# A change to a kernel

A Trainium2 kernel in raw Bass. Each change is traced through the code before it is run; then its result is given, and at the end why.

## The inputs

From the reference program:

~~~python
D_MODEL = 1024
BATCH = 1
SEQ = 512
DEPTH = 1
DEC_BATCH = 8
DEC_SEQ = 1
PAST_LEN = 2048
PAGE_SIZE = 128
RET_HEADS = 4
RET_DK = 128
RET_DV = 128
RET_WIDTH = RET_HEADS * RET_DV
RET_CHUNK = 128
ROPE_BASE = 10000.0
DIFF_HEADS = 4
DIFF_DH = 64
DIFF_DV = 2 * DIFF_DH
DIFF_WIDTH = DIFF_HEADS * DIFF_DV
DIFF_SCALE = DIFF_DH ** -0.5
Q_BLOCK = 128
MIX_WIDTH = RET_WIDTH + DIFF_WIDTH
IN_SIZES = (RET_HEADS * RET_DK, RET_HEADS * RET_DK, RET_WIDTH, RET_WIDTH,
            DIFF_HEADS * 2 * DIFF_DH, DIFF_HEADS * 2 * DIFF_DH, DIFF_WIDTH)
IN_WIDTH = sum(IN_SIZES)
IN_SPLITS = tuple(int(v) for v in np.cumsum(IN_SIZES)[:-1])
N_BUCKETS = 32
MAX_DISTANCE = 128
MEM_LEN = 256
MEM_HEADS = 4
MEM_DH = D_MODEL // MEM_HEADS
PEER_HEADS = 8
N_KEYS = 128
N_EXPERTS = N_KEYS * N_KEYS
PEER_TOPK = 16
PEER_DQ = 256
PEER_DHALF = PEER_DQ // 2
PEER_BLOCK = 128
PEER_V_SCALE = 0.2
EPS = 1e-6
NEG_INF = -1e30
kernel_name = "hybrid_retention_diffattn_peer_step"
~~~

The reference program's inputs, by name, type and shape:

~~~text
x_prompt: float32 [1, 512, 1024]
x_sample: float32 [8, 1, 1024]
mem_prompt: float32 [1, 256, 1024]
cache_diff_k: float32 [1, 160, 128, 4, 2, 64]
cache_diff_v: float32 [1, 160, 128, 4, 128]
page_table: int32 [8, 16]
state_ret: float32 [1, 8, 4, 128, 128]
cache_mem_k: float32 [1, 8, 256, 4, 256]
cache_mem_v: float32 [1, 8, 256, 4, 256]
g_mix: float32 [1, 1024]
w_in: float32 [1, 1024, 3584]
w_out: float32 [1, 1024, 1024]
lam_q1: float32 [1, 64]
lam_k1: float32 [1, 64]
lam_q2: float32 [1, 64]
lam_k2: float32 [1, 64]
rel_bias: float32 [32, 4]
g_cross: float32 [1, 1024]
g_mem: float32 [1, 1024]
w_mq: float32 [1, 1024, 1024]
w_mk: float32 [1, 1024, 1024]
w_mv: float32 [1, 1024, 1024]
w_mo: float32 [1, 1024, 1024]
g_ffn: float32 [1, 1024]
w_pq: float32 [1, 1024, 2048]
sub_keys: float32 [1, 8, 2, 128, 128]
peer_u: float32 [1, 16384, 1024]
peer_v: float32 [1, 16384, 1024]
g_final: float32 [1024]
~~~

## The kernel

This version passes the check below. Parts that the changes do not touch are left out, as marked.

~~~python
from contextlib import ExitStack
import math
import numpy as np
import concourse.bass as bass
from concourse import mybir
F32 = mybir.dt.float32
U32 = mybir.dt.uint32
I32 = mybir.dt.int32
ALU = mybir.AluOpType
ACT = mybir.ActivationFunctionType
AX = mybir.AxisListType
P = 128
D = 1024
KD = D // P
SEQ = 512
NBLK = SEQ // P
DB = 8
NB = NBLK + 1
SMP = NBLK
ROWS = [P] * NBLK + [DB]
# ... lines 21 to 23 left out
H = 4
# ... lines 25 to 134 left out
    out, uses, last, count = {}, [0] * 17, [None] * 17, {"u": 0, "v": 0}
# ... lines 136 to 169 left out
WTILES = ([("w_in", 512 * c, k) for c, k in ((4, "dq"), (5, "dk"), (6, "dv"))]
          + [("w_mk", 512 * i, "mem") for i in range(2)] + [("w_mv", 512 * i, "mem") for i in range(2)]
          + [("w_in", 512 * c, k) for c, k in ((3, "rg"), (0, "rq"), (1, "rk"), (2, "rv"))]
          + [(name, 512 * i, kind + str(g)) for g in range(len(GROUPS))
             for name, kind, n in (("w_out", "mix", 2), ("w_mq", "mq", 2), ("w_mo", "mo", 2), ("w_pq", "pq", 4))
             for i in range(n)])
X_ORDER = (SMP, 0, 1, 2, 3)
JOBS = [(t, u) for t, (_, _, k) in enumerate(WTILES) if k[0:2] != "pq"
        for u in (range(NMEM) if k == "mem" else GROUPS[int(k[-1])] if k[-1] in "012" else X_ORDER if k == "dq" else range(NB))]
BY_DVE = ("rq", "rk", "mix0", "mo0", "mix1", "mo1", "mix2", "mo2")
def job_kind(j):
    return WTILES[JOBS[j][0]][2]
def first_job(kind):
    return next(j for j in range(len(JOBS)) if job_kind(j) == kind)
def taken_by(j):
    dve = job_kind(j) in BY_DVE
    return dve, sum((job_kind(i) in BY_DVE) == dve for i in range(j + 1))
TILES = ([(kind, b, g) for kind in ("k", "v") for b in range(DB) for g in range(GRP)] )
TILE_BY_DVE = ("k",)
MTILES = [(kind, b) for kind in ("mk", "mv") for b in range(DB)]
def first_tile(kind):
    return next(t for t, w in enumerate(WTILES) if w[2] == kind)
# ... lines 192 to 198 stand in the diff
        if kind == "v" and b >= LATE:
            slot = (GRP * (b - LATE) + g) % RING
        else:
            slot = (b * GRP + g) % 4 if kind == "v" else (b * GRP + g) % RING
        out.append((slot, uses[slot], last[slot]))
        uses[slot] += 1
        last[slot] = n
    return out
TILE_SLOT = plan_tiles()
def tile_used(n):
    dve = TILES[n][0] in TILE_BY_DVE
    past_states = not dve and n - DB * GRP >= GRP * LATE + LATE_FIRST
    return dve, sum((TILES[i][0] in TILE_BY_DVE) == dve for i in range(n + 1)) + (DB if past_states else 0)
SEMS = """smp_scores_taken mtile_in0 mtile_in1 ident_loaded sq_saved const_loaded small_loaded mem_loaded x_loaded
        gains_loaded w_loaded0 w_loaded1 tile_in0 tile_in1 tile_in2 tile_used_dve tile_used_pe ss_cleared
        sumsq_done inv_done rstd_done xn_ready turned xt_done job_ready job_taken_dve job_taken_act vstep astep
        mem_stored0 mem_stored1 mem_stored2 mem_stored3 new_kv_stored lam_sums lam_exp line_ps line_row
        line_stored toe_loaded past_ps past_ready kvidx_ready rows_turned rowsT_done scores_ready sc_biased
        nmax_ready exp_done w_ready wmat_turned wT_ready av_done dif_taken srow_saved s_scored colmax_turned
        maxbc_ready sexp_done esum_ready z_ready coef_ready pv_done om_ready dif_row_ready rqd_ready ret_scores
        ret_sc_ready ret_out ret_state ret_rows rqm_ready kexp_ready outer_ready ns_ready state_stored hsq_ready
        hrstd_done mix_ready x_again done_stored final_ready mkr_loaded mkr_turned mkT_done mv_loaded cs_ready
# ... lines 221 to 226 left out
        tile_in3 largest_ready clargest_ready x_in_ps ns_stored states_loaded""".split()
def build(nc, x_prompt, x_sample, mem_prompt, cache_diff_k, cache_diff_v, page_table, state_ret, cache_mem_k,
# ... lines 229 to 232 left out
    with ExitStack() as ctx:
        A = ctx.enter_context(nc.sbuf_tensor("arena", [P, SBW], F32))
        PS = ctx.enter_context(nc.psum_tensor("ps", [P, 8, 512], F32))
# ... lines 236 to 260 left out
        DV = at("r2", 0, 2560).rearrange("p (b d) -> p b d", b=NB)
        RK = at("r2", 2560, 2560).rearrange("p (b d) -> p b d", b=NB)
        RQ, RV, RKEY = RK, RK, DV
        RG = at("r2", 5120, 2560).rearrange("p (b d) -> p b d", b=NB)
        QR = at("r2", 0, NB * D).rearrange("p (b d) -> p b d", b=NB)
# ... lines 266 to 268 left out
        S = at("s", 0, 1024)
# ... lines 270 to 290 left out
        SQ = [at("t", 0, 1536), at("toe", 0, 1536)]
# ... lines 292 to 324 left out
        TURN = 7
        N_MIX = {0: TURN}
# ... lines 327 to 329 left out
        for g, blocks in enumerate(GROUPS):
            for name in ("cross", "q", "o", "ffn"):
                for b in blocks:
                    N_EV[name, b] = n
                    n += 1
                    for m in ASIDE.get((name, b), ()):
                        N_MIX[m] = n
# ... lines 337 to 349 left out
        new_states = ring_values + LATE_FIRST + DB
# ... lines 351 to 443 left out
        def _(sp):
            m = mem_prompt.rearrange("b (u p) d -> p (b u) d", p=P)
            sp.dma_start(X0[:, NMEM:NMEM + NBLK, :], x_prompt.rearrange("b (u p) d -> p (b u) d", p=P)).then_inc(s["x_loaded"], 16)
# ... lines 447 to 449 left out
            for t, (name, c0, kind) in enumerate(WTILES):
# ... lines 451 to 461 left out
                if kind == "mq0" and c0 == 0:
                    sp.wait_ge(s["ret_out"], NBLK)
# ... lines 464 to 469 left out
                    sp.wait_ge(s["tile_used_pe"], ring_values)
                    sp.dma_start(MKR, mk_p.rearrange("l b (u p) h d -> p (l b u) (h d)", p=P)).then_inc(s["mkr_loaded"], 16)
                    sp.dma_start(MV, mv_p.rearrange("l b (u p) h d -> p (l b u) (h d)", p=P)).then_inc(s["mv_loaded"], 16)
                if kind in ("mq1", "mq2") and c0 == 0:
                    sp.wait_ge(s["xn_ready"], TURN + 2 * FIRST_OF[int(kind[2])])
                    sp.dma_start(G, g_cross[0].partition_broadcast(P)).then_inc(s["gains_loaded"], 16)
                if kind in ("mo0", "mo1", "mo2") and c0 == 0:
# ... lines 477 to 479 left out
                if kind == f"pq{LAST}" and c0 == 0:
                    for n, (mkind, b) in enumerate(MTILES):
# ... lines 482 to 484 left out
                        elif n == 1:
                            sp.wait_ge(s["cs_ready"], NBLK)
# ... lines 487 to 489 left out
                if kind == "pq0" and c0 == 0:
                    sp.wait_ge(s["co_taken"], 1)
                    sp.dma_start(SKR, sub_keys[0].rearrange("h c k d -> k (h c) d")).then_inc(s["sk_loaded"], 16)
                if kind == "pq0" and c0 == 1024:
                    sp.wait_ge(s["tile_used_pe"], all_values)
                    sp.dma_start(HR[:, 1:NBLK, :], x_prompt.rearrange("b (u p) d -> p (b u) d", p=P)[:, 1:NBLK, :]).then_inc(s["x_again"], 16)
# ... lines 496 to 503 left out
                sp.dma_start(W[t % 2], w[:, :, c0:c0 + 512]).then_inc((s["w_loaded0"], s["w_loaded1"])[t % 2], 16)
            sp.wait_ge(s["xn_ready"], TURN + 2 * NB)
            sp.dma_start(G, g_final.partition_broadcast(P)).then_inc(s["gains_loaded"], 16)
            for i, b in enumerate((0, 1, 2, SMP, 3)):
                sp.wait_ge(s["final_ready"], i + 1)
                if b == SMP:
                    sp.dma_start(y_sample.rearrange("b t d -> (b t) d"), QR[0:DB, b, :]).then_inc(s["done_stored"], 16)
                else:
                    sp.dma_start(yp[b], QR[:, b, :]).then_inc(s["done_stored"], 16)
            sp.wait_ge(s["done_stored"], 16 * NB)
        @block.gpsimd
        def _(pool):
            pool.wait_ge(s["kvidx_ready"], 1)
            for n, (kind, b, g) in enumerate(TILES):
# ... lines 518 to 527 left out
                elif before is not None:
                    dve, c = tile_used(before)
                    pool.wait_ge(s["tile_used_dve"] if dve else s["tile_used_pe"], c)
# ... lines 531 to 536 left out
                if n == DB * GRP + LATE * GRP:
                    pool.wait_ge(s["job_ready"], first_job("rv") + NB)
# ... lines 539 to 541 left out
                    for i in range(DB):
                        pool.dma_start(NEW_STATE[i], state_ret[0, i].rearrange("h d e -> d h e")).then_inc(s["states_loaded"], 16)
                    pool.wait_ge(s["ret_out"], NBLK)
# ... lines 545 to 550 left out
            pool.wait_ge(s["turned"], N_MIX[3] + 1)
# ... lines 552 to 574 left out
        def _(act):
# ... lines 576 to 591 left out
            def xt_copy(n, dst, r):
                act.wait_ge(s["turned"], n + 1)
                act.copy(dst, turn_banks(n).rearrange("p (k t) -> p k t", k=KD)[:, :, 0:r]).then_inc(s["xt_done"], 1)
            def xt_block(n, b):
                xt_copy(n, XT[:, :, P * b:P * b + ROWS[b]], ROWS[b])
            def job_rows(j):
                return P if job_kind(j) == "mem" else ROWS[JOBS[j][1]]
            def take(j, dst):
                act.wait_ge(s["job_ready"], j + 1)
                func = ACT.Silu if job_kind(j) == "rg" else ACT.Copy
                if job_rows(j) == P:
                    act.activation(dst, PS[:, PSUM_JOB + j % 2, :], func).then_inc(s["job_taken_act"], 1)
                    return
                for q in range(4):
                    last = act.activation(dst[:, P * q:P * q + P], PS[32 * q:32 * q + DB, PSUM_JOB + j % 2, P * q:P * q + P], func)
                last.then_inc(s["job_taken_act"], 1)
            act.wait_ge(s["x_loaded"], 32)
            sumsq(0, [(NMEM + b, ROWS[b], X0[0:ROWS[b], NMEM + b, :]) for b in range(NB)], PS[:, 0:2, :].rearrange("p a c -> p (a c)"))
            for n, b in enumerate(X_ORDER):
                xt_block(n, b)
            take(first_job("dq"), RK[0:DB, SMP, :])
# ... lines 613 to 620 left out
            def take_extra(j):
                t, u = JOBS[j]
                if job_kind(j) == "rg":
                    take(j, RG[0:ROWS[u], u, :])
                    return
                name, c0, _ = WTILES[t]
# ... lines 627 to 629 left out
                take(j, MSTAGE[i % 4])
                taken(j)
                act.dma_start(mem_out[name][u][:, c0:c0 + 512], MSTAGE[i % 4]).then_inc(mem_stored[i % 4], 16)
# ... lines 633 to 635 left out
            for h in range(H):
                take(first_job("dq") + 1 + h, DQT[:, h, 0:SEQ])
            for u in range(NMEM):
                xt_copy(NB + u, XTM[:, :, P * u:P * u + P], P)
            for kind, dst, outp, outs in (("dk", RG, kp_out, ks_out), ("dv", DV, vp_out, vs_out)):
                for b in range(NB):
                    j = first_job(kind) + b
                    take(j, dst[0:ROWS[b], b, :])
                    taken(j)
                    act.dma_start(outs if b == SMP else outp[b], dst[0:ROWS[b], b, :]).then_inc(s["new_kv_stored"], 16)
# ... lines 646 to 657 left out
            for st in range(NBLK * H + 2):
                if st < NBLK * H:
# ... lines 660 to 668 left out
                if 1 <= st <= NBLK * H:
# ... lines 670 to 672 left out
                    if q >= 2:
                        act.wait_ge(s["av_done"], q - 1)
                    act.copy(WT[q % 2][:, 0:n], PS[:, 6, 0:n]).then_inc(s["wT_ready"], 1)
                if st >= 2:
                    q = st - 2
                    if q % H == H - 1:
                        act.wait_ge(s["av_done"], q + 1)
                        act.copy(DIF[:, q // H, :], PS[:, 7, :]).then_inc(s["dif_taken"], 1)
            act.wait_ge(s["s_scored"], 1)
            act.activation(S, S, ACT.Exp).then_inc(s["sexp_done"], 1)
            act.wait_ge(s["s_scored"], 2)
            act.activation(sself_e[0:DB], sself_e[0:DB], ACT.Exp).then_inc(s["sexp_done"], 1)
            act.wait_ge(s["rowsT_done"], 2 * NB)
            for b in range(NB):
                take(first_job("rv") + b, RV[0:ROWS[b], b, :])
            act.wait_ge(s["ret_state"], NBLK)
            act.dma_start(state_p[0, 0].rearrange("h d e -> d h e"), STATE.rearrange("p (h e) -> p h e", h=H)
                          ).then_inc(s["state_stored"], 16)
            def head_sqrt(n, b0, b1, c0=0, c1=2 * H):
                act.wait_ge(s["hsq_ready"], n + 1)
# ... lines 693 to 699 stand in the diff
            def weight_gelu(b):
                act.wait_ge(s["u_used"], used_through("u", b))
                act.activation(DOTS, DOTS, ACT.Gelu).then_inc(s["gelu_done"], 1)
            def x_to_ps(b):
                act.copy(x_copy(b), QR[:, b, :]).then_inc(s["x_in_ps"], 1)
            def keep_weights(b):
                act.wait_ge(s["w_turned"], b + 1)
                link(act.copy(WTS, PS[:, 7 if b < 2 else 4, P:2 * P]))
            def spread(b, n):
                if n >= 2 or b:
                    act.wait_ge(s["v_used"], used_before("v", b, CHUNK * max(n - 1, 0)))
                act.copy(WX[n % 2].rearrange("p (j c) -> p j c", j=4)[:, :, 30:64:33],
                         WTS.rearrange("p (j c) -> p j c", j=4)[:, :, 2 * n:2 * n + 2]).then_inc(s["wx_ready"], 1)
            def expert_step(g, place):
                b, (h0, h1) = V_STEPS.get((g, *place), (0, (0, 0)))
                if (g, *place) == SUM_PLACE:
                    act.wait_ge(s["y_ready"], 1)
                    x_to_ps(1)
                for c in range(2):
                    if (g, *place) == GELU_PLACE[c]:
# ... lines 720 to 724 left out
                    if h % 2 == 0 and h < 2 * (NSEL // CHUNK) - 2:
                        spread(b, h // 2 + 1)
            def keep_sample_scores(x):
                act.wait_ge(s["rs_ready"], NSUB * LAST + x + 1)
                act.copy(SSC[0:DB, NK * x:NK * x + NK], PS[0:DB, 2 * (x % 2) + 1, 0:NK]).then_inc(s["smp_scores_taken"], 1)
            def gate_exp(b):
                act.wait_ge(s["gate_arg"], PICKS.index(b) + 1)
                act.activation(GATE[0:ROWS[b], b, :], GATE[0:ROWS[b], b, :], ACT.Exp).then_inc(s["gate_exp_done"], 1)
            for g, blocks in enumerate(GROUPS):
                prompt = [b for b in blocks if b != SMP]
                if g == 1:
                    act.wait_ge(s["xn_ready"], TURN + 2)
                    act.wait_ge(s["dif_row_ready"], DB + 1)
                    x_to_ps(0)
                for i in range(2 * len(blocks)):
                    expert_step(g, ("mix", i))
                expert_step(g, ("norm", 0))
                act.wait_ge(s["job_taken_dve"], taken_by(first_job(f"mq{g}") - 1)[1])
                sumsq(2 + 2 * g, h_rows(blocks), junk)
# ... lines 744 to 758 stand in the diff
                        act.wait_ge(s["ns_ready"], i + 1)
                        act.dma_start(state_s[0, i].rearrange("h d e -> d h e"), NEW_STATE[i]).then_inc(s["ns_stored"], 16)
                for b in blocks:
                    xt_block(N_EV["q", b], b)
                for st in prompt + [prompt[-1] + 1]:
                    if st in prompt:
                        act.wait_ge(s["cmax_ready"], st + 1)
                        if st >= 2:
                            act.wait_ge(s["ce_turned"], st - 1)
                        for h in range(H):
                            z = H * (st % 2) + h
                            last = act.activation(CE[st % 2][:, h, :], PS[:, 2 * (st % 2) + h // 2, MEM * (h % 2):MEM * (h % 2) + MEM],
                                                  ACT.Exp, bias=cneg[:, z:z + 1], scale=MSCALE, accum_out=csum[:, z:z + 1])
                        last.then_inc(s["cexp_done"], 1)
                    if st > prompt[0]:
                        q = st - 1
                        act.wait_ge(s["ce_turned"], q + 1)
                        if q >= 2:
                            act.wait_ge(s["co_ready"], q - 1)
# ... lines 778 to 786 left out
                if g == 0:
                    act.wait_ge(s["ns_stored"], 16 * DB)
                    head_sqrt(2, SMP, NB, 0, H)
                for b in blocks:
                    xt_block(N_EV["o", b], b)
                if g == 0:
                    xt_block(N_MIX[2], 2)
# ... lines 794 to 799 left out
                if g == 0:
                    xt_block(N_MIX[3], 3)
                for b in blocks:
                    xt_block(N_EV["ffn", b], b)
                tokens = sum(ROWS[b] for b in blocks)
# ... lines 805 to 843 left out
        def _(dve):
# ... lines 845 to 865 left out
            for n, b in enumerate(X_ORDER):
                if n >= 2:
                    dve.wait_ge(s["turned"], n - 1)
                normed(0, NMEM + b, ROWS[b], X0[0:ROWS[b], NMEM + b, :], G, XN[n % 2]).then_inc(s["xn_ready"], 1)
# ... lines 870 to 889 left out
            def rows_t(e, dst):
                b = e % NB
                r = ROWS[b]
# ... lines 893 to 919 left out
            def rotary(j, dst, tq, scratch):
                b = JOBS[j][1]
                r = ROWS[b]
# ... lines 923 to 936 left out
                tt(d4[:, :, 1, :], a4[:, :, 1, :], c4[:, :, 0, :], ALU.add).then_inc(s["ret_rows"], 1)
            def turned_row(kind, b, dst, tq, scratch=(ROT_A, ROT_B)):
                if kind == "rk" or b:
                    dve.wait_ge(s["ret_rows"], b + NB * (kind == "rk"))
                rotary(first_job(kind) + b, dst, tq, scratch)
            for st in range(NBLK * H + 1):
# ... lines 943 to 948 left out
                if st < NBLK * H:
# ... lines 950 to 973 left out
            dve.wait_ge(s["w_ready"], NBLK * H)
            dve.wait_ge(s["wmat_turned"], NBLK * H)
            for b in range(NBLK * H - first_rq, NB):
                turned_row("rq", b, RQ, 0)
            dve.wait_ge(s["new_kv_stored"], 16 * NSTORES)
            dve.wait_ge(s["av_done"], NBLK * H)
            for b in range(NB):
                rows_t(NB + b, DQT)
            turned_row("rk", 0, RKEY, 2)
            turned_row("rk", 1, RKEY, 2)
            dve.wait_ge(s["tile_used_dve"], DB * GRP)
            dve.wait_ge(s["ret_rows"], NB + 2)
# ... lines 986 to 1009 left out
            for b in (2, 3):
                turned_row("rk", b, RKEY, 2)
# ... lines 1012 to 1014 left out
            turned_row("rk", SMP, RKEY, 2)
# ... lines 1016 to 1028 left out
            def retention_decay(i):
# ... lines 1030 to 1033 left out
                tt(RKD.rearrange("p (h d) -> p h d", h=H), RKEY[:, i, :].rearrange("p (h d) -> p h d", h=H),
# ... lines 1035 to 1037 left out
            def retention_state(i):
                dve.wait_ge(s["rqd_ready"], i + 1)
                dve.wait_ge(s["ret_out"], i + 1)
                dve.tensor_copy(RKEY[:, i, :], PS[:, 2, :])
# ... lines 1042 to 1066 left out
            def head_norm(n, b0, b1, squares):
                r, w = ROWS[b0], 512 * (b1 - b0)
                for sq, src in zip(squares, (RKEY, DIF)):
                    last = tt(sq[0:r, 0:w].rearrange("p (b d) -> p b d", b=b1 - b0), src[0:r, b0:b1, :], src[0:r, b0:b1, :], ALU.mult)
                link(last)
                for i, sq in enumerate(squares):
                    last = dve.tensor_reduce(hss[0:r, b0:b1, H * i:H * i + H],
                                             sq[0:r, 0:w].rearrange("p (b h d) -> p b h d", b=b1 - b0, h=H), AX.X, ALU.add)
                link(last)
                part = hss[:, b0:b1, :]
                link(dve.tensor_scalar(part, part, 1.0 / P, EPS, ALU.mult, ALU.add))
                dve.reciprocal(part, part).then_inc(s["hsq_ready"], 1)
                dve.wait_ge(s["hrstd_done"], n + 1)
                link(dve.tensor_scalar(hss[:, b0:b1, H:2 * H], hss[:, b0:b1, H:2 * H], 1.0 - LAM_INIT, None, ALU.mult))
                for b in range(b0, b1):
                    def heads(x):
                        return x[0:r, b, :].rearrange("p (h d) -> p h d", h=H)
                    link(tt(heads(RKEY), heads(RKEY), hss[0:r, b, 0:H].unsqueeze(2).broadcast_to([r, H, P]), ALU.mult))
                    tt(RKEY[0:r, b, :], RKEY[0:r, b, :], RG[0:r, b, :], ALU.mult)
                    tt(heads(DIF), heads(DIF), hss[0:r, b, H:2 * H].unsqueeze(2).broadcast_to([r, H, P]), ALU.mult
                       ).then_inc(s["mix_ready"], 1)
            def sample_half(n, half, square):
                src = (RKEY, DIF)[half][0:DB, SMP, :]
# ... lines 1090 to 1107 left out
            def state_rows_laid():
                dve.wait_ge(s["job_taken_act"], taken_by(first_job("rv") + SMP)[1])
                dve.memset(KEYS4, 0.0)
                link(dve.memset(VALUES4, 0.0))
                for h in range(H):
                    dve.tensor_copy(KEYS4[32 * h:32 * h + DB, :], RKEY[0:DB, SMP, P * h:P * h + P])
                    last = dve.tensor_copy(VALUES4[32 * h:32 * h + DB, P * h:P * h + P], RV[0:DB, SMP, P * h:P * h + P])
                link(last)
                one_key(0)
                one_key(1)
            def new_state(b):
                if 1 <= b < DB - 1:
                    one_key(b + 1)
                st = NEW_STATE[b]
                link(tt(st, st, gam4, ALU.mult))
                dve.wait_ge(s["outer_ready"], b + 1)
                tt(st, st, PS[:, b % 2, :].rearrange("p (h e) -> p h e", h=H), ALU.add).then_inc(s["ns_ready"], 1)
            for b in range(LATE):
                value_sums(b)
                if b < NBLK:
                    if b:
                        retention_decay(b)
# ... lines 1130 to 1136 stand in the diff
                    c0, r = WTILES[t][1], ROWS[b]
                    dve.wait_ge(s["job_ready"], j + 1)
                    wide = 512 if r == P else P
                    for q in range(512 // wide):
                        h = HR[0:r, b, c0 + P * q:c0 + P * q + wide]
                        last = tt(h, h, PS[32 * q:32 * q + r, PSUM_JOB + j % 2, P * q:P * q + wide], ALU.add)
                    last.then_inc(s["job_taken_dve"], 1)
                    expert_step(g, (kind, i))
            def dot_products(b, k0, k1):
                if k0 < k1:
                    dve.wait_ge(s["x_in_ps"], b + 1)
                for k in range(k0, k1):
                    row = row_landed(dve, "u", b, k)
                    dve.tensor_tensor_reduce(row, row, x_copy(b), 1.0, 0.0, ALU.mult, ALU.add,
                                             DOTS[:, k:k + 1]).then_inc(s["u_used"], 1)
            def row_weights(b):
                dve.wait_ge(s["gelu_done"], PICKS.index(b) + 1)
                tt(GATE[:, b, :], GATE[:, b, :], DOTS, ALU.mult).then_inc(s["weight_ready"], 1)
            def expert_step(g, place):
                b, rows = U_STEPS.get((g, *place), (0, (0, 0)))
# ... lines 1157 to 1163 left out
            def add_expert_rows(b):
                banks = 0 if b == SMP else 6
                r = ROWS[b]
# ... lines 1167 to 1188 left out
            def select_heads(b, h0):
                r = ROWS[b]
# ... lines 1191 to 1244 left out
            def gate_args(b):
                r = ROWS[b]
# ... lines 1247 to 1249 left out
            def gates(b):
                r = ROWS[b]
                gate3 = GATE[0:r, b, :].rearrange("p (h k) -> p h k", h=PH)
                dve.wait_ge(s["gate_exp_done"], PICKS.index(b) + 1)
                link(dve.tensor_reduce(bsum[0:r], gate3, AX.X, ALU.add))
                link(dve.reciprocal(bsum[0:r], bsum[0:r]))
                tt(gate3, gate3, bsum[0:r].unsqueeze(2).broadcast_to([r, PH, TOPK]), ALU.mult).then_inc(s["gates_done"], 1)
                dve.wait_ge(s["gates_done"], PICKS.index(b) + 1)
            for g, blocks in enumerate(GROUPS):
                prompt = [b for b in blocks if b != SMP]
                if g == 0:
                    dve.wait_ge(s["state_stored"], 16)
                dve.wait_ge(s["x_again"], 16 if g == 0 else 48)
                residual("mix", g)
                invert(2 + 2 * g)
                dve.wait_ge(s["gains_loaded"], 16 * (2 + 2 * g))
                for i, b in enumerate(blocks):
                    if i >= 2:
                        dve.wait_ge(s["turned"], N_EV["cross", b] - 1)
                    normed(2 + 2 * g, b, ROWS[b], HR[0:ROWS[b], b, :], G, XN[i % 2]).then_inc(s["xn_ready"], 1)
# ... lines 1270 to 1289 stand in the diff
                    if st in prompt:
                        z = slice(H * (st % 2), H * (st % 2) + H)
                        dve.wait_ge(s["cs_ready"], st + 1)
                        link(dve.tensor_reduce(cneg[:, z], PS[:, 2 * (st % 2):2 * (st % 2) + 2, :].rearrange("p a (c m) -> p (a c) m", c=2),
                                               AX.X, ALU.max, negate=True))
                        dve.tensor_scalar(cneg[:, z], cneg[:, z], MSCALE, None, ALU.mult).then_inc(s["cmax_ready"], 1)
                        if g == 0:
                            value_sums(LATE + 1)
                    if st > prompt[0]:
                        q = st - 1
                        z = slice(H * (q % 2), H * (q % 2) + H)
                        dve.wait_ge(s["co_ready"], q + 1)
                        link(dve.reciprocal(csum[:, z], csum[:, z]))
                        tt(QR[:, q, :].rearrange("p (h d) -> p h d", h=H),
                           PS[:, 2 * (q % 2):2 * (q % 2) + 2, :].rearrange("p a (c d) -> p (a c) d", c=2),
                           csum[:, z].unsqueeze(2).broadcast_to([P, H, MDH]), ALU.mult).then_inc(s["co_taken"], 1)
                    expert_step(g, ("cross", st))
                if g == LAST:
                    for b in range(DB):
                        mtile_arrived(dve, b)
# ... lines 1310 to 1322 left out
                    dve.wait_ge(s["cmaxbc_ready"], 1)
                    tt(CS4, CS4, PS[:, 5, 0:32].rearrange("p (b h) -> p b h", b=DB).unsqueeze(2).broadcast_to([P, DB, NMEM, H]),
                       ALU.subtract).then_inc(s["cs_scored"], 1)
                    dve.wait_ge(s["csexp_done"], 1)
                    link(dve.tensor_reduce(cesum.rearrange("p (b h) -> p b h", b=DB), CS4.rearrange("p b j h -> p b h j"), AX.X, ALU.add))
                    dve.tensor_copy(CEREP.rearrange("p b (x h) -> p b x h", h=H),
                                    cesum.rearrange("p (b h) -> p b h", b=DB).unsqueeze(2).broadcast_to([P, DB, 32, H])
                                    ).then_inc(s["cesum_ready"], 1)
                    dve.wait_ge(s["cz_ready"], 1)
                    link(dve.reciprocal(crz, PS[:, 4, 0:DB]))
                    link(tt(crsel, const("csel").rearrange("p (i b) -> p i b", i=2), crz.unsqueeze(1).broadcast_to([P, 2, DB]), ALU.mult))
                    for i in range(2):
                        last = tt(ccl[:, i], mask8, crsel[:, i].unsqueeze(2).broadcast_to([P, DB, DB]), ALU.mult)
                    last.then_inc(s["ccoef_ready"], 1)
                    for b in range(DB):
                        dve.wait_ge(s["cpv_done"], b + 1)
                        if b >= 2:
                            dve.wait_ge(s["crow_ready"], b - 1)
                        tt(COM[b % 2], PS[:, b % 2, :], const("hmask4"), ALU.mult).then_inc(s["com_ready"], 1)
                        expert_step(g, ("mv", b))
# ... lines 1343 to 1349 stand in the diff
                dve.wait_ge(s["gains_loaded"], 16 * (3 + 2 * g))
                dve.wait_ge(s["turned"], N_EV["ffn", blocks[0]])
                for b in blocks:
                    normed(3 + 2 * g, b, ROWS[b], HR[0:ROWS[b], b, :], G, QR[:, b, :]).then_inc(s["xn_ready"], 1)
                if g == 0:
                    value_sums(LATE + 2)
                    dve.wait_ge(s["ns_stored"], 16 * DB)
                    for e in range(4):
                        dve.wait_ge(s["sk_turned"], e + 1)
                        dve.tensor_copy(SKT[:, 4 * e:4 * e + 4, :].rearrange("p x k -> p (x k)"), PS[:, e, :]).then_inc(s["skT_done"], 1)
                    dve.wait_ge(s["dif_row_ready"], DB)
                    dve.tensor_copy(DIF[0:DB, SMP, :], PS[0:DB, 7, :]).then_inc(s["dif_row_ready"], 1)
                for x in range(NSUB):
                    dve.wait_ge(s["rs_ready"], NSUB * g + x + 1)
                    for step in range(5):
                        for b in prompt:
                            last, read = top16(step, TV[b][:, x, :], TI[b][:, x, :].bitcast(U32),
                                               PS[:, 2 * (x % 2), NK * b:NK * b + NK], WORK[:, b, :])
                        if step == 4:
                            last.then_inc(s["rs_taken"], 1)
# ... lines 1370 to 1381 left out
            def final_norm(stage, blocks):
                invert(stage)
                dve.wait_ge(s["gains_loaded"], 16 * (2 + 2 * len(GROUPS)))
                for b in blocks:
                    normed(stage, b, ROWS[b], HR[0:ROWS[b], b, :], G, QR[:, b, :]).then_inc(s["final_ready"], 1)
# ... lines 1387 to 1425 left out
        def _(pe):
            def turn(n, chunks, r):
                if n >= 2:
                    pe.wait_ge(s["xt_done"], n - 1)
# ... lines 1430 to 1436 left out
            for n, b in enumerate(X_ORDER):
                pe.wait_ge(s["xn_ready"], n + 1)
                turn(n, pieces(XN[n % 2], ROWS[b]), ROWS[b])
# ... lines 1440 to 1454 left out
            pe.wait_ge(s["xt_done"], NB)
            def job(j):
                t, u = JOBS[j]
                r = P if job_kind(j) == "mem" else ROWS[u]
# ... lines 1459 to 1476 left out
            def jobs(kind, between=None):
                done = [j for j in range(len(JOBS)) if job_kind(j) == kind]
                for j in done:
                    job(j)
                    if between:
                        between(j - done[0])
            def rows_turn(e, row, b, ready, count):
                r = ROWS[b]
# ... lines 1485 to 1490 left out
            jobs("dq")
# ... lines 1492 to 1494 left out
            pe.wait_ge(s["xt_done"], TURN)
            jobs("dk", line)
            jobs("dv")
# ... lines 1498 to 1503 left out
            for st in range(NBLK * H + 2):
                if st < NBLK * H:
# ... lines 1506 to 1516 left out
                if 1 <= st <= NBLK * H:
# ... lines 1518 to 1535 left out
            pe.wait_ge(s["dif_taken"], NBLK)
# ... lines 1537 to 1554 left out
            def value_tile(b, g):
# ... lines 1556 to 1562 left out
                c0 = 128 * b + 32 * g
                for j in range(TPR):
                    last = pe.matmul(PS[32 * j:32 * j + 32, 6, :], S[:, c0:c0 + 32],
                                     tile_home(n)[:, 512 * j:512 * j + 512], start=(g == 0), stop=(g == GRP - 1 and j > 0))
                last.then_inc(s["tile_used_pe"], 1)
# ... lines 1568 to 1573 left out
            def late_values(count):
                for i in range(late_done[0], late_done[0] + count):
                    value_tile(LATE + i // GRP, i % GRP)
                late_done[0] += count
            for b in range(NB):
                rows_turn(NB + b, RQ[:, b, :], b, s["ret_rows"], b + 1)
            jobs("rk", lambda i: largest(i - 3))
            for b in range(NB):
                rows_turn(2 * NB + b, RKEY[:, b, :], b, s["ret_rows"], NB + b + 1)
# ... lines 1583 to 1589 left out
            def retention_rows(i):
                pe.wait_ge(s["job_taken_act"], taken_by(first_job("rv") + i)[1])
# ... lines 1592 to 1599 left out
                        pe.matmul(PS[:, 2, P * h:P * h + P], RQD[:, P * h:P * h + P], STATE[:, P * h:P * h + P],
                                  start=False, stop=True)
                    last = pe.matmul(PS[:, 3, P * h:P * h + P], RKD[:, P * h:P * h + P], RV[:, i, P * h:P * h + P],
                                     start=True, stop=True)
                last.then_inc(s["ret_out"], 1)
            def between_rv(i):
                if i == 0:
                    pe.wait_ge(s["rowsT_done"], 3 * NB)
                    largest(3)
                    retention_scores(0)
                    values(0)
                else:
                    retention_rows(i - 1)
                    values(i)
                    if i < NBLK:
                        retention_scores(i)
            def mixed_pieces(b):
                return pieces(RKEY[:, b, :], ROWS[b]) + pieces(DIF[:, b, :], ROWS[b])
            def xt_ready(n):
                pe.wait_ge(s["xt_done"], n)
# ... lines 1620 to 1629 stand in the diff
                    pe.wait_ge(s["ns_ready"], b - 1)
                pe.matmul(PS[:, b % 2, :], KEXP[b % 2], VALUES4, start=True, stop=True).then_inc(s["outer_ready"], 1)
            def state_rows(b):
                pe.wait_ge(s["ns_ready"], b + 1)
                for h in range(H):
                    last = pe.matmul(PS[32 * h:32 * h + DB, 2, P * h:P * h + P], RQM[:, h, b, :], NEW_STATE[b][:, h, :],
                                     start=False, stop=(b == DB - 1 and h == H - 1), skip_group_check=True)
# ... lines 1637 to 1649 stand in the diff
            def weights_turned(b):
                pe.wait_ge(s["weight_ready"], PICKS.index(b) + 1)
                pe.transpose(PS[:, 7 if b < 2 else 4, P:2 * P], GATE[:, b, :], ident).then_inc(s["w_turned"], 1)
            def expert_rows(b, h):
                n, i = h // 2, h % 2
                pe.wait_ge(s["wx_ready"], (NSEL // CHUNK) * b + n + 1)
                for j in range(4):
                    row = row_landed(pe, "v", b, CHUNK * n + 4 * i + j)
                    for half in range(2):
                        last = pe.matmul(PS[32 * j:32 * j + 32, 6 + half, :], window(n, i, j), row[:, 512 * half:512 * half + 512],
                                         start=(n == 0 and i == 0), stop=(n == NSEL // CHUNK - 1 and i == 1))
                    last.then_inc(s["v_used"], 1)
            def expert_step(g, place):
                for b in range(2):
                    if (g, *place) == NUMBERS_PLACE[b]:
                        numbers_turned(b)
                    if (g, *place) == TURN_PLACE[b]:
                        weights_turned(b)
                        if b:
                            pe.wait_ge(s["y_ready"], 1)
                b, halves = V_STEPS.get((g, *place), (0, (0, 0)))
                for h in range(*halves):
                    expert_rows(b, h)
                late_values(LATE_PLACES.get((g, *place), 0))
            LATE_PLACES = {(0, "cross", 0): 2, (0, "cross", 1): 1, (0, "mo", 0): 1, (0, "mo", 1): 1}
# ... lines 1675 to 1694 stand in the diff
                    xt_ready(N_MIX[3 if g == 1 else SMP] + 1)
                    jobs(f"mix{g}", lambda i: expert_step(g, ("mix", i)))
                expert_step(g, ("norm", 0))
                expert_step(g, ("norm", 1))
                if g:
                    pe.wait_ge(s["idxt_ready"], g)
                for i, b in enumerate(blocks):
                    pe.wait_ge(s["xn_ready"], TURN + 2 * FIRST_OF[g] + i + 1)
                    turn(N_EV["cross", b], pieces(XN[i % 2], ROWS[b]), ROWS[b])
                xt_ready(N_EV["cross", blocks[-1]] + 1)
                if g == 1:
                    mixed_turn(SMP)
                jobs(f"mq{g}", lambda i: query_step(g, i))
                for i, b in enumerate(blocks):
                    pe.wait_ge(s["job_taken_act"], taken_by(first_job(f"mq{g}") + len(blocks) + i)[1])
                    turn(N_EV["q", b], pieces(QR[:, b, :], ROWS[b]), ROWS[b])
                xt_ready(N_EV["q", blocks[-1]] + 1)
                pe.wait_ge(s["mv_loaded"], 16)
                for st in prompt + [prompt[-1] + 1]:
                    if st in prompt:
# ... lines 1715 to 1740 left out
                if g == LAST:
                    pe.wait_ge(s["co_taken"], NBLK)
                    for b in range(DB):
                        if b >= 2:
                            pe.wait_ge(s["tile_used_dve"], DB * GRP + b - 1)
                        for i in range(2):
                            last = pe.matmul(PS[:, 2 * (b % 2) + i, :], sel[0:DB, b, :], QR[0:DB, SMP, 512 * i:512 * i + 512],
# ... lines 1748 to 1757 left out
                    last.then_inc(s["cz_ready"], 1)
                    pe.wait_ge(s["ccoef_ready"], 1)
                    def cweigh(b):
                        pe.wait_ge(s["com_ready"], b + 1)
                        for i in range(2):
                            last = pe.matmul(PS[0:DB, 4 + i, :], ccl[:, i, b, :], COM[b % 2],
                                             start=(b == 0), stop=(b == DB - 1), skip_group_check=True)
                        last.then_inc(s["crow_ready"], 1)
                    for b in range(DB):
                        if b >= 2:
                            pe.wait_ge(s["com_ready"], b - 1)
                        mtile_arrived(pe, DB + b)
                        w = CS[:, 32 * (b // 4):32 * (b // 4) + 32]
                        for j in range(NMEM):
                            for i in range(2):
                                q = 32 * (2 * j + i)
                                last = pe.matmul(PS[q:q + 32, b % 2, :], w, SLOT[b % 2][:, D * j + 512 * i:D * j + 512 * i + 512],
                                                 start=True, stop=True)
                        last.then_inc(s["cpv_done"], 1)
                        if b >= 1:
# ... lines 1778 to 1785 stand in the diff
                    else:
                        pe.wait_ge(s["crow_ready"], DB + 1)
                    turn(N_EV["o", b], pieces(QR[:, b, :], ROWS[b]), ROWS[b])
                if g == 0:
                    mixed_turn(2)
                xt_ready(N_EV["o", blocks[-1]] + 1)
                jobs(f"mo{g}", lambda i: expert_step(g, ("mo", i)))
                if g == 0:
                    mixed_turn(3)
                expert_step(g, ("ffn", 0))
                expert_step(g, ("ffn", 1))
                for i, b in enumerate(blocks):
                    pe.wait_ge(s["xn_ready"], TURN + 2 * FIRST_OF[g] + len(blocks) + i + 1)
                    turn(N_EV["ffn", b], pieces(QR[:, b, :], ROWS[b]), ROWS[b])
                xt_ready(N_EV["ffn", blocks[-1]] + 1)
                if g == 0:
                    weigh(DB - 1)
                    pe.wait_ge(s["sk_loaded"], 16)
                    for e in range(4):
                        for k in range(4):
# ... lines 1806 to 1808 left out
                tokens, first = sum(ROWS[b] for b in blocks), P * blocks[0]
                def router_scores(x):
# ... lines 1811 to 1815 left out
                    for b in blocks:
                        r = ROWS[b]
# ... lines 1818 to 1834 left out
            def sample_x(k):
                pe.wait_ge(s["u_used"], used_through("u", 3) + max(k - 1, 0))
                for i in range(2):
                    last = pe.matmul(PS[:, 2 * (k % 2) + i, :], sel[0:DB, k, :], QR[0:DB, SMP, 512 * i:512 * i + 512],
# ... lines 1839 to 1890 left out
~~~

## The check

Each version is built for the chip and then run in the instruction-level simulator with its race detector on. The run must end, and the outputs must be finite and agree with the reference within bounds. A version can fail by a data race, a semaphore race, a deadlock, NaN or inf, wrong values, a read of memory that it has not written, or a refusal by the build. The simulator fills memory that was never written with NaN and refuses most reads of bytes that still belong to an earlier tile. The race detector takes semaphore waits and drains, with what follows from them, as order. Queue order serves between TensorE's matmuls and transposes, except in the row-tile case below; on another engine it does not order a compute instruction's write after an earlier compute instruction's read, whatever the distance. It also counts as data races, when nothing orders them, two engines on one PSUM bank and 32-partition quadrant, reads included; two matmuls from different row tiles of one tiling mode into one bank and quadrant; and two Pool instructions in which different Q7 cores both read or both write the same 16 partitions, the cores being counted from each operand's start partition. A wait on an engine's compute instruction covers its earlier compute instructions. Most reads of SBUF or PSUM bytes last written under another tensor's name are refused, padding included.

## Change 1, to the kernel above

~~~diff
--- before.py
+++ after.py
@@ -192,7 +192,7 @@
 def tile_no(kind, b, g=0):
     return TILES.index((kind, b, g))
 LATE = 5
-LATE_FIRST = 5
+LATE_FIRST = 0
 def plan_tiles():
     out, uses, last = [], [0] * 4, [None] * 4
     for n, (kind, b, g) in enumerate(TILES):
@@ -693,7 +693,6 @@
                 act.activation(hss[:, b0:b1, c0:c1], hss[:, b0:b1, c0:c1], ACT.Sqrt).then_inc(s["hrstd_done"], 1)
             head_sqrt(0, 0, 1)
             xt_block(N_MIX[0], 0)
-            head_sqrt(1, 1, NBLK)
             junk = PS[:, 4:6, :].rearrange("p a c -> p (a c)")
             def h_rows(blocks):
                 return [(b, ROWS[b], HR[0:ROWS[b], b, :]) for b in blocks]
@@ -744,15 +743,17 @@
                 expert_step(g, ("norm", 1))
                 for b in blocks:
                     xt_block(N_EV["cross", b], b)
+                if g == 0:
+                    head_sqrt(1, 1, NBLK)
                 if g == 1:
                     head_sqrt(3, SMP, NB, H, 2 * H)
                     xt_block(N_MIX[SMP], SMP)
                 for i, j in enumerate(j for j in range(len(JOBS)) if job_kind(j) == f"mq{g}"):
                     t, b = JOBS[j]
                     c0 = WTILES[t][1]
+                    take(j, QR[0:ROWS[b], b, c0:c0 + 512])
                     if g == 0 and i == 1:
                         xt_block(N_MIX[1], 1)
-                    take(j, QR[0:ROWS[b], b, c0:c0 + 512])
                     expert_step(g, ("mq", i))
                 if g == 0:
                     for i in range(DB):
@@ -1130,7 +1131,14 @@
                     retention_state(b)
                 if b == 3:
                     head_norm(0, 0, 1, SQ)
-            head_norm(1, 1, NBLK, SQ)
+            state_rows_laid()
+            dve.wait_ge(s["states_loaded"], 16 * DB)
+            for b in range(DB):
+                new_state(b)
+            dve.wait_ge(s["tile_used_pe"], new_states)
+            for h in range(H):
+                last = dve.tensor_copy(RKEY[0:DB, SMP, P * h:P * h + P], PS[32 * h:32 * h + DB, 2, P * h:P * h + P])
+            last.then_inc(s["ret_rows"], 1)
             def residual(kind, g):
                 for i, j in enumerate(j for j in range(len(JOBS)) if job_kind(j) == kind + str(g)):
                     t, b = JOBS[j]
@@ -1270,20 +1278,13 @@
                 if g == 1:
                     sample_half(3, 1, at("t", 3584, 512))
                 if g == 0:
+                    head_norm(1, 1, NBLK, SQ)
                     value_sums(LATE)
-                    state_rows_laid()
                     dve.wait_ge(s["tile_used_pe"], ring_values)
                     for e in range(4):
                         dve.wait_ge(s["mkr_turned"], e + 1)
                         dve.tensor_copy(MKT[:, 2 * e:2 * e + 2, :].rearrange("p k m -> p (k m)"), PS[:, e, :]
                                         ).then_inc(s["mkT_done"], 1)
-                    dve.wait_ge(s["states_loaded"], 16 * DB)
-                    for b in range(DB):
-                        new_state(b)
-                    dve.wait_ge(s["tile_used_pe"], new_states)
-                    for h in range(H):
-                        last = dve.tensor_copy(RKEY[0:DB, SMP, P * h:P * h + P], PS[32 * h:32 * h + DB, 2, P * h:P * h + P])
-                    last.then_inc(s["ret_rows"], 1)
                 for i in range(2 * len(blocks)):
                     expert_step(g, ("mq", i))
                 for st in prompt + [prompt[-1] + 1]:
@@ -1343,7 +1344,6 @@
                     dve.wait_ge(s["crow_ready"], DB)
                     dve.tensor_copy(QR[0:DB, SMP, :], PS[0:DB, 4:6, :].rearrange("p a c -> p (a c)")).then_inc(s["crow_ready"], 1)
                 if g == 0:
-                    dve.wait_ge(s["ret_rows"], 2 * NB + 1)
                     sample_half(2, 0, at("t", 2048, 512))
                 residual("mo", g)
                 invert(3 + 2 * g)
@@ -1620,10 +1620,6 @@
             def mixed_turn(b):
                 pe.wait_ge(s["mix_ready"], b + 1)
                 turn(N_MIX[b], mixed_pieces(b), ROWS[b])
-            jobs("rv", between_rv)
-            mixed_turn(0)
-            xt_ready(N_MIX[0] + 1)
-            jobs("mix0", lambda i: late_values(2))
             def outer(b):
                 pe.wait_ge(s["kexp_ready"], b + 1)
                 if b >= 2:
@@ -1637,13 +1633,17 @@
                 last.then_inc(s["tile_used_pe"], 1)
             def new_states_made():
                 pe.wait_ge(s["rqm_ready"], 1)
-                pe.wait_ge(s["mkT_done"], 4)
+                pe.wait_ge(s["xt_done"], N_MIX[0] + 1)
                 pe.matmul(PS[:, 2, :], zeros, const("decayT"), start=True, stop=False, skip_group_check=True)
                 outer(0)
                 for b in range(DB):
                     if b < DB - 1:
                         outer(b + 1)
                     state_rows(b)
+            jobs("rv", between_rv)
+            mixed_turn(0)
+            new_states_made()
+            jobs("mix0", lambda i: late_values(2 * i))
             def numbers_turned(b):
                 pe.wait_ge(s["picked"], PH * PICKS.index(b) + PH)
                 pe.transpose(PS[:, 3 if b < 2 else 4, 0:P], IDXF, ident).then_inc(s["idx_turned"], 1)
@@ -1675,20 +1675,19 @@
             def query_step(g, i):
                 expert_step(g, ("mq", i))
                 if g == 0 and i == 0:
-                    mixed_turn(1)
+                    late_values(2)
+                    pe.wait_ge(s["ret_rows"], 2 * NB + 1)
                     pe.wait_ge(s["mkr_loaded"], 16)
                     for e in range(4):
-                        if e == 2:
-                            late_values(1)
-                            xt_ready(N_MIX[1] + 1)
                         for k in range(2):
                             for m in range(NMEM):
                                 last = pe.transpose(PS[:, e, MEM * k + P * m:MEM * k + P * m + P],
                                                     MKR[:, m, P * (2 * e + k):P * (2 * e + k) + P], ident)
                         last.then_inc(s["mkr_turned"], 1)
                 if g == 0 and i == 1:
-                    new_states_made()
-                    late_values(2)
+                    pe.wait_ge(s["mkT_done"], 4)
+                    mixed_turn(1)
+                    late_values(3)
             for g, blocks in enumerate(GROUPS):
                 prompt = [b for b in blocks if b != SMP]
                 if g:
@@ -1778,8 +1777,6 @@
                             cweigh(b - 1)
                         expert_step(g, ("mv", b))
                     cweigh(DB - 1)
-                if g == 0:
-                    pe.wait_ge(s["ret_rows"], 2 * NB + 1)
                 for b in blocks:
                     if b < NBLK:
                         pe.wait_ge(s["co_taken"], b + 1)
~~~

### Trace

1. The diff, hunk by hunk.
 - `LATE_FIRST` goes 5→0. This touches `tile_used`, `new_states` and the `tile_used_pe` counts.
 - ACT: `head_sqrt(1, 1, NBLK)` moves from before group 0 to after its cross `xt_block`. This touches `hss`, `hsq_ready`, `hrstd_done`.
 - ACT: in the mq loop, `take(j, QR[...])` now precedes `xt_block(N_MIX[1], 1)`. This touches QR, XT, `turned`, `xt_done`.
 - DVE: `head_norm(1, ...)` leaves the place before `residual`. State rows, `new_state` and the copy of bank 2 into `RKEY[0:DB, SMP]` go there.
 - DVE: in group 0, `head_norm(1, ...)` now follows `normed` and precedes `value_sums(LATE)`; the state block is gone from there.
 - DVE: the `ret_rows` wait before `sample_half(2, ...)` is dropped.
 - PE: `jobs("rv")` and `mixed_turn(0)` move below `state_rows`, with `new_states_made()` before mix0; its `mkT_done` wait becomes one on `xt_done`. Mix0 calls `late_values(2 * i)`.
 - PE: `query_step` gets `late_values(2)`, the `ret_rows` wait, and `mixed_turn(1)` after job 1, then `late_values(3)`.
 - PE: the `ret_rows` wait before the "o" turns is removed.

2. Do the counts of late tiles still add up? The old code had `late_values(2)` per mix0 job and `late_values(1)` at `e == 2` before the states. With LATE_FIRST = 5, mix0 has two jobs, so group 0 holds one block, block 0. The remaining calls were 2, then `LATE_PLACES` 2+1+1+1 = 5, for 12 = 3 batches × GRP 4. New: mix0 gives 0 at i=0 and 2 at i=1, since `between(j - done[0])` passes 0 and 1. `query_step` gives 2 and 3, the places give 5, again 12. All late tiles now come after the eight `state_rows` increments, which agrees with `(DB if past_states else 0)` for every late index. `new_states` = ring_values + 0 + 8 is reached exactly when `state_rows(7)` completes.

3. Can the early state block deadlock? PE issues `mixed_turn(0)`, which needs `mix_ready` 1 from `head_norm(0, 0, 1, SQ)`. ACT serves it with `head_sqrt(0, 0, 1)`, then `xt_block(N_MIX[0], 0)`, so `xt_done` reaches 8. DVE goes to `state_rows_laid()`, whose rv wait is met by ACT's earlier takes. `states_loaded` comes from Pool before any late value tile. First trip: outer(0), outer(1), then `state_rows(0)` waits `ns_ready` 1. Middle trip: outer(4) waits `ns_ready` 3, met by new_state(2). Last trip: `state_rows(7)` waits `ns_ready` 8. DVE at new_state(b) needs `outer_ready` b+1, and PE issues outer(b+1) before `state_rows(b)`. No cycle appears. Where `rqm_ready` is incremented is left out.

4. Is bank 2 free for the decay accumulation? Retention output there was read by `retention_state` before `head_norm(0)`, and `mixed_turn(0)` waited on that. If turn 7 used bank 2, the new wait on `xt_done` 8 closes it. Nothing else printed enters bank 2 before DVE's copy: mix0 uses the PSUM_JOB banks, and value tiles use bank 6. The mkr transposes enter banks 0 to 3 only after `pe.wait_ge(s["ret_rows"], 2 * NB + 1)`. That wait also covers the later removed ones, since PE is past it, and DVE itself made the SMP row; DVE's own write completion is observed through PE's later chain `mkr_turned`.

5. `value_sums(LATE)` on DVE needs four late tiles. PE gives 2 in mix0 and 2 after mq0 job 0. Before that point DVE needs `hrstd_done` 2, which ACT gives after its cross copy and before the first mq take. Of ACT's group 0 work, PE's job 0 needs only the cross copy. The order is feasible. Tiles 4 to 6 follow `mkT_done` 4, hence follow `value_sums(LATE)`.

6. Does the swapped order on ACT expose an overlap? The layout says `DV = at("r2", 0, 2560)` with 512 columns per block, `RKEY` is `DV`, and `QR = at("r2", 0, NB * D)` with 1024 per block. So RKEY block 0 is words 0..511 and block 1 is words 512..1023. QR block 0 is words 0..1023. The mq0 jobs are (c0=0, block 0) and (c0=512, block 0). Trip i=0 takes into words 0..511, that is RKEY block 0. Its reader `mixed_turn(0)` was covered by turn 7's `xt_block`, so this is clean. Trip i=1 takes into `QR[0:128, 0, 512:1024]`, words 512..1023, exactly `RKEY[:, 1, :]`.

7. What orders that write against users of RKEY block 1? In the old code ACT ran `xt_block(N_MIX[1], 1)` first, and its `act.wait_ge(s["turned"], n + 1)` proved the transposes of RKEY block 1 finished. Now the take comes first and waits only `job_ready` for mq0 job 1. PE issues that job before `query_step(0, 1)`, and `mixed_turn(1)` stands inside that call, after `mkT_done` 4. So the reading transposes `pieces(RKEY[:, b, :], ROWS[b])` with b=1 are issued after the job whose completion frees ACT to overwrite their source.

8. Might PE instead be ordered after the take? `mixed_turn(1)` waits `mkT_done` 4 and `mix_ready` 2, both from DVE, and inside `turn` an `xt_done` count of n-1, at most the cross copy made before either take. DVE's relevant ACT wait is `hrstd_done` 2, also before the takes. No wait on `job_taken_act` for job 1 stands before the turn; that one comes with the "q" turn afterwards. The ACT write and the PE read of words 512..1023 are therefore unordered in both directions.

9. The DVE side has the same overlap. `head_norm(1, 1, NBLK, SQ)` rewrites `RKEY[0:r, 1, :]` after `hrstd_done` 2. PE's path to mq0 job 1 passes late tiles, `ret_rows`, `mkr_loaded` and transposes, none printed as waiting for `mix_ready` 2. ACT's take may meet DVE's multiplication too. Should the take land first, the mixed row of block 1 holds query data, so values would also be wrong.

10. Does the delayed `head_norm(1)` clash over SQ at "t" 0 and "toe" 0? Where XN, MKR and KEYS4 sit is left out, so nothing is claimed there.

11. Weighing. Counts, banks and waits of the moved state block hold on the printed lines, and no deadlock is seen. The certain fault is the take of mq0 job 1 into words that `mixed_turn(1)` still has to read, with no semaphore between ACT and PE. A race detector sees it whatever the timing; corrupted values for block 1 are the consequence and rank second. The forecast is a data race.

Verdict before the run: it fails with a data race (chance of passing: 3 in 100).

### Result

The version failed with a data race.

~~~text
RaceCondition: Single-core race (core 0)
WRITE(arena) without proper synchronization with prior op READ(arena) which is PE instruction #1046, but this WRITE is only synchronized with PE instructions through #1045.
Prior Instruction I-10417 :  PE Matmult wait:S[xt_done]>=8 out=[dt.float32@ps_set+1024:[[4096, 128], [1, 128]]] in=[dt.float32@arena_set:[[52887, 128], [1, 128]], dt.float32@arena_set+28487:[[52887, 128], [1, 128]]] start_tensor_calc=True stop_tensor_calc=True is_transpose=True tile_size=(128, 128) tile_position=(0, 0) 
Current Instruction I-5017 : ACT Activation wait:S[job_ready]>=47 out=[dt.float32@arena_set+28487:[[52887, 128], [1, 512]]] in=[dt.float32@ps_set+2048:[[4096, 128], [1, 512]], 0, 1, 0] func=ActivationFunctionType.Copy  update:S[job_taken_act]++1
Prior Instruction Traceback:
  File 
~~~

## Trying a fix

Steps 6 to 8 found this. PE #1046 is the `mixed_turn(1)` transpose reading `RKEY[:, 1, :]` at arena+28487; the ACT Activation waiting `job_ready`>=47 writes `QR[:, 0, 512:1024]` there, covered only through #1045. ACT must again wait for `turned` before this take; that also covers step 9.

~~~diff
--- before.py
+++ after.py
@@ -752,7 +752,7 @@
                     t, b = JOBS[j]
                     c0 = WTILES[t][1]
-                    take(j, QR[0:ROWS[b], b, c0:c0 + 512])
                     if g == 0 and i == 1:
                         xt_block(N_MIX[1], 1)
+                    take(j, QR[0:ROWS[b], b, c0:c0 + 512])
                     expert_step(g, ("mq", i))
                 if g == 0:
~~~

`xt_block` waits for the completed turn, itself behind `mix_ready` 2, so both PE's reads and DVE's rewrite of block 1 precede the take. No cycle appears: PE issues job 1 before the turn, and `mkT_done` 4 and `hrstd_done` 2 need only ACT work before this trip. Counts stay unchanged. A later fault behind the moved states or left-out layouts remains possible, but the printed waits favour a pass. Chance of passing: 87 in 100.

The patched version passed the check.

The run confirms that the take of mq0 job 1 was the fault and that the restored order adds no deadlock; the patched version was not run on a chip. The patch cures it. It gives up one line of the change, the overlap of this take with `mixed_turn(1)`. RKEY blocks 2 and 3 lie in QR block 1, which group 1 takes after their `xt_block` calls, so no second place needs mending. The other hunks passed together, and none was tested alone.

## Why change 1 failed

The deciding rule, from the page "Trainium Architecture — The Big Picture" of the Trainium skill, is that the engines run in parallel and synchronize only through semaphores.

Before the change, `act.wait_ge(s["turned"], n + 1)` inside `xt_block` protected these words.

A chip is exposed too: PE additionally waits for `mkT_done` 4 and `mix_ready` 2 while ACT may overwrite its source. The actual values on a chip were not run.

The trace in hindsight. The forecast was right. Steps 6 to 8 decided it and hold.

Step 9's second race, the take against DVE's `head_norm(1, 1, NBLK, SQ)` on RKEY block 1, is not named by the message. The patched version does not have it, since `turned` 10 follows `mixed_turn(1)`, which waits for `mix_ready` 2.

Step 3 left `rqm_ready` open, step 4 the banks of turn 7, and step 10 the SQ overlap, all on left-out lines. The patched version keeps those parts as the change made them, so its pass clears them for the check.

To carry over. When a write is moved ahead of a wait on another engine, map its destination onto every aliased view of the arena and find which wait still proves that the earlier reads and writes of those words have finished.
